# A change to a kernel

A Trainium2 kernel in raw Bass. Each change is traced through the code before it is run; then its result is given, and at the end why.

## The inputs

From the reference program:

~~~python
D_MODEL = 1024
BATCH = 1
SEQ = 128
DEPTH = 1
DEC_BATCH = 1
DEC_SEQ = 1024
PAST_LEN = 128
GRID_W = 64
D_MIX = D_MODEL
D_POOL = D_MIX // 2
POOL_WINDOWS = (2, 4, 8, 16)
POOL_GROUP = D_POOL // len(POOL_WINDOWS)
D_SSM = D_MIX - D_POOL
SSM_P = 16
SSM_G = D_SSM // SSM_P
SSM_N = 64
D_FF = 4 * D_MODEL
EPS = 1e-6
kernel_name = "hybrid_pool_s5_dit_prefix_step"
F32 = jnp.float32
_drawn_inputs = setup_inputs
def setup_inputs(seed: int = 0) -> dict:
    key = jax.random.key(seed)
    ks = iter(jax.random.split(key, 40))
    def nrm(shape, scale):
        return jax.random.normal(next(ks), shape, F32) * scale
    n_idx = jnp.arange(SSM_N, dtype=F32)
    return {
        "x_prompt": nrm((BATCH, SEQ, D_MODEL), 1.0),
        "x_sample": nrm((DEC_BATCH, DEC_SEQ, D_MODEL), 1.0),
        "state_ssm": nrm((DEC_BATCH, DEPTH, 2, SSM_G, SSM_N, 2), 0.3),
        "c": nrm((DEC_BATCH, D_MODEL), 1.0),
        "c_ctx": nrm((D_MODEL,), 1.0),
        "norm_mix": 1.0 + nrm((DEPTH, D_MODEL), 0.02),
        "norm_mlp": 1.0 + nrm((DEPTH, D_MODEL), 0.02),
        "w_ada": nrm((DEPTH, D_MODEL, 6 * D_MODEL), 0.5 * D_MODEL ** -0.5),
        "b_ada": nrm((DEPTH, 6 * D_MODEL), 0.02),
        "w_in": nrm((DEPTH, D_MODEL, D_MIX), D_MODEL ** -0.5),
        "w_out": nrm((DEPTH, D_MIX, D_MODEL), D_MIX ** -0.5),
        "pool_w": nrm((DEPTH, len(POOL_WINDOWS), POOL_GROUP, POOL_GROUP), POOL_GROUP ** -0.5),
        "pool_scale": 1.0 + nrm((DEPTH, D_POOL), 0.1),
        "ssm_a_re": -0.5 + nrm((DEPTH, 2, SSM_G, SSM_N), 0.01),
        "ssm_a_im": math.pi * n_idx + nrm((DEPTH, 2, SSM_G, SSM_N), 0.01),
        "ssm_log_dt": jax.random.uniform(next(ks), (DEPTH, 2, SSM_G), F32,
                                         math.log(1e-3), math.log(1e-1)),
        "ssm_b_re": nrm((DEPTH, 2, SSM_G, SSM_N, SSM_P), (0.5 / SSM_P) ** 0.5),
        "ssm_b_im": nrm((DEPTH, 2, SSM_G, SSM_N, SSM_P), (0.5 / SSM_P) ** 0.5),
        "ssm_c_re": nrm((DEPTH, 2, SSM_G, SSM_P, SSM_N), (0.5 / SSM_N) ** 0.5),
        "ssm_c_im": nrm((DEPTH, 2, SSM_G, SSM_P, SSM_N), (0.5 / SSM_N) ** 0.5),
        "ssm_d": nrm((DEPTH, SSM_G, SSM_P), 1.0),
        "ssm_w_glu": nrm((DEPTH, D_SSM, D_SSM), D_SSM ** -0.5),
        "w_mlp1": nrm((DEPTH, D_MODEL, D_FF), D_MODEL ** -0.5),
        "w_mlp2": nrm((DEPTH, D_FF, D_MODEL), D_FF ** -0.5),
        "norm_out": 1.0 + nrm((D_MODEL,), 0.02),
    }
def setup_inputs(seed=0):
    import zlib
    import numpy as np
    out = dict(_drawn_inputs(seed))
    spreads = {}
    factors = {'state_ssm': 4.738,
     'norm_mix': 3.119,
     'norm_mlp': 6.582,
     'pool_scale': 2.874,
     'ssm_a_re': 4.353,
     'ssm_c_re': 5.579,
     'ssm_c_im': 5.411,
     'norm_out': 2.856}
    for name, (base, spread) in spreads.items():
        noise = np.random.default_rng([zlib.crc32(name.encode()), seed]).standard_normal(out[name].shape)
        drawn = base * np.exp(spread * noise) if base else spread * noise
        out[name] = __import__('jax').numpy.asarray(drawn.astype(out[name].dtype))
    for name, factor in factors.items():
        out[name] = (out[name] * factor).astype(out[name].dtype)
    return out
~~~

## The kernel

This version passes the check below. Parts that the changes do not touch are left out, as marked.

~~~python
import concourse.bass as bass
from concourse import mybir
F32 = mybir.dt.float32
F32R = mybir.dt.float32r
ALU = mybir.AluOpType
ACT = mybir.ActivationFunctionType
P = 128
D = 1024
KB = D // P
LAT, CTX = 1024, 128
T = LAT + CTX
TT = T // P
TG = 384
NG = T // TG
L = 8
CL, CC = LAT // L, CTX // L
CH = CL + CC
G, N, SP = 32, 64, 16
Q = 2 * G
DFF = 4 * D
FC = 256
NFC = DFF // FC
ROWS, GW = 16, 64
# ... lines 24 to 26 left out
PITCH = GW + 8
PADDED = 31 * PITCH + 8
CPAD = CTX + 16
KBYTE = 1024
RESERVED = 16 * KBYTE + 128
def build(nc, x_prompt, x_sample, state_ssm, c, c_ctx, norm_mix, norm_mlp, w_ada, b_ada, w_in, w_out, pool_w,
          pool_scale, ssm_a_re, ssm_a_im, ssm_log_dt, ssm_b_re, ssm_b_im, ssm_c_re, ssm_c_im, ssm_d,
          ssm_w_glu, w_mlp1, w_mlp2, norm_out, inv_count, y_prompt, y_sample, new_state):
    V, S, PE, GP = nc.vector, nc.scalar, nc.tensor, nc.gpsimd
    def at(name, shape, offset, dt=F32):
        return nc.alloc_sbuf_tensor_at(name, list(shape), dt, offset=offset)
    R_X, R_W, R_RAW, R_A, R_U, R_P, R_S, R_C = (RESERVED + k * 512 for k in (0, 144, 208, 240, 304, 340, 376, 395))
    XH = at("x_hi", [P, KB, T], R_X, F32R)
    XL = at("x_lo", [P, KB, T], R_X + 36 * KBYTE, F32R)
# ... lines 41 to 58 stand in the diff
        for x in shape[1:]:
# ... lines 60 to 66 stand in the diff
    SR, SH, C0, NR, DEN, RD = (tiny(n, [Q, N]) for n in ("sine", "half_sine", "cosine", "nom", "den", "rden"))
    M1, M2, M3, M4 = (tiny(f"m{i}", [Q, N]) for i in range(4))
    TAB = tiny("tables", [Q, 4, P])
# ... lines 70 to 77 left out
    PR = at("pow_re", [P, L + 1, Q], R_C + 4096)
    PI = at("pow_im", [P, L + 1, Q], R_C + 6400)
    ID = at("identity", [P, P], R_C + 8704)
# ... lines 81 to 91 stand in the diff
    BIAS2 = [at(f"ada_bias2_{i}", [1, 512], o) for i, o in enumerate((R_X + 70 * KBYTE, R_A, R_A + 30 * KBYTE))]
    C1 = at("c_signed", [P, Q, SP], R_W)
# ... lines 94 to 108 left out
    Y = at("y_chunks", [P, G, CH], R_U)
# ... lines 110 to 123 left out
    HT1 = [at(f"h1_tile{i}", [P, KB, P], o3 + 24 * KBYTE + i * 4 * KBYTE) for i in range(2)]
# ... lines 125 to 129 left out
    BANK = [nc.alloc_psum_tensor(f"bank{i}", [P, 512], F32) for i in range(8)]
    def scratch(name, shape):
        return nc.dram_tensor(name, shape, F32, kind="Internal").ap()
# ... lines 133 to 140 stand in the diff
             "ca", "ca_ready", "sc_p", "sc_r", "sc_h", "cx_h", "gates_w", "bias_even_in", "bias_odd_in", "pw_in",
             "kk_mm", "kk_ready", "loc_in", "yd_w", "yr0", "yr1", "yr2",
# ... lines 143 to 146 left out
    s = type("Sems", (), sem)
# ... lines 148 to 159 stand in the diff
        if w < N_IN:
# ... lines 161 to 163 left out
    in_v = w_in[0].rearrange("(k p) n -> p k n", p=P)
# ... lines 165 to 175 left out
        cols = slice((g + 1) * TG, (g + 2) * TG)
# ... lines 177 to 179 left out
    def turn_banks(t, odd):
        return (BANK[4], BANK[5]) if t % 2 == 0 else (BANK[odd], BANK[odd + 1])
    LAG = 3
# ... lines 183 to 185 left out
    def ctx(buf, lo, hi):
        return buf[:, PADDED + 8 + lo:PADDED + 8 + hi]
# ... lines 188 to 194 stand in the diff
        then(copy(ctx(a_, 0, CTX), POOL[:, gi, LAT:T]))
        first, last = 8 * PITCH + 8, (8 + ROWS - 1) * PITCH + 8 + GW
        for st in range(gi + 1):
            back, ahead = (1, 0) if st == 0 else (1 << (st - 1), 1 << (st - 1))
            ext = w // 2 - (1 << st)
            lo, hi = first - ext, last + ext
# ... lines 201 to 221 left out
    uds = [s.ud_w0, s.ud_w1, s.ud_w2, s.ud_w3]
    @block.sync
    def _(sp):
        def free(n):
            m = n - 4
            if m < 0:
                return
# ... lines 229 to 235 stand in the diff
                sp.wait_ge(s.w_split, N_IN + m - FIRST_GLU + 1)
        def load(n, dst, src):
            free(n)
            sp.dma_start(dst, src).then_inc(raw_in[n % 4], 16)
        def load_ada(n, i):
            part, k = PARTS[i // KB], i % KB
# ... lines 242 to 251 stand in the diff
        for i in range(4):
            load_ada(FIRST_ADA2 + i, N_ADA0 + i)
        for half in range(2):
# ... lines 255 to 258 left out
            for j in range(L):
                dst = U[j * SP:(j + 1) * SP, g0:g0 + 16, :]
# ... lines 261 to 264 left out
        for k, src in enumerate((ssm_c_re, ssm_c_im, ssm_c_re)):
# ... lines 266 to 317 left out
    def _(gp):
# ... lines 319 to 323 left out
        GP.memset(SGN[0:N, :], -1.0).then_inc(s.sgn_ready, 1)
        gp.wait_ge(s.sgn_ready, 1)
        GP.memset(SGN[N:P, :], 1.0).then_inc(s.sgn_ready, 1)
# ... lines 327 to 339 stand in the diff
            for i in range(2):
                GP.memset(PAD[i][:], 0.0).then_inc(s.pad_zero, 1)
                gp.wait_ge(s.pad_zero, 2 * gi + i + 1)
            gp.dma_start(INV[:], inv_count[gi].partition_broadcast(P)).then_inc(s.inv_in, 16)
        gp.wait_ge(s.wbt, 2 * L)
        for gi in range(4):
# ... lines 346 to 390 left out
        with gp.Fori(0, NFC) as ch:
            for i in range(18):
# ... lines 393 to 395 left out
                GP.tensor_tensor(a, a, BT[i % 4][:], ALU.add).then_inc(s.acc, 1)
    @block.scalar
    def _(act):
# ... lines 399 to 414 stand in the diff
        S.activation(SR[:], RT[:], ACT.Sin).then_inc(s.tab_sin, 1)
        S.activation(SH[:], RT[:], ACT.Sin, scale=0.5).then_inc(s.tab_sin, 1)
        def stats(t, src, dump, base):
# ... lines 418 to 440 stand in the diff
                act.wait_ge(s.cx_h, 1)
            elif w < N_IN + 4:
                act.wait_ge(s.mm_act, 84)
            elif w in (N_IN + 6, N_IN + 7):
                act.wait_ge(s.mm_act, A_STRAIGHT)
            else:
# ... lines 447 to 505 stand in the diff
            act.wait_ge(s.mm_act, a + 1)
            src = BANK[a % 4][:, 0:2 * CH].rearrange("p (g c) -> p g c", g=2)
# ... lines 508 to 518 left out
        for b in range(8):
            act.wait_ge(s.c_mm, b + 1)
            src = BANK[6 + b % 2]
            S.activation(C1[:, 8 * b:8 * b + 8, :].rearrange("p q c -> p (q c)"), src[:, 0:P], ACT.Copy, scale=CSG[:])\
             .then_inc(s.c_ready, 1)
# ... lines 524 to 559 stand in the diff
                S.activation(POOL[:, gi, g * TG:(g + 1) * TG], BANK[a % 4][:, 0:TG], ACT.Copy, scale=COL[:, 32 + gi:33 + gi])\
                 .then_inc(s.ev_act, 1)
# ... lines 562 to 590 left out
        for t in range(1, TT + LAG + 1):
            u = t - 1
            if u < TT:
# ... lines 594 to 602 stand in the diff
            if i >= 2:
# ... lines 604 to 607 left out
        def act_chunk(ch, last=False):
# ... lines 609 to 627 left out
    def _(dve):
        count = [0]
        def then(ins):
            count[0] += 1
            ins.then_inc(s.dve, 1)
            dve.wait_ge(s.dve, count[0])
        tt, ts, stt = V.tensor_tensor, V.tensor_scalar, V.scalar_tensor_tensor
        then(V.memset(PR[:, 0, :], 1.0))
        V.memset(PI[:, 0, :], 0.0).then_inc(s.tabs, 1)
        V.memset(EPSB[:], EPS).then_inc(s.tabs, 1)
# ... lines 638 to 644 stand in the diff
        then(ts(KT[:], TH[:], 0.15915494309189535, MAGIC, ALU.mult, ALU.add))
        V.tensor_scalar(KT[:], KT[:], MAGIC, None, ALU.subtract).then_inc(s.tab_th, 1)
# ... lines 647 to 671 left out
        def to_state(d, j0):
            q0 = d * G
            for j in range(j0, j0 + 4):
# ... lines 675 to 683 left out
                dve.wait_ge(s.wbt, d * L + j + 1)
        def normed(t, src, dst, base):
# ... lines 686 to 709 stand in the diff
        then(V.tensor_copy(PI[:, 1, :], tb[:, 1, :]))
# ... lines 711 to 716 left out
        for n in (1, 2, 4):
            br = PR[:, n, :].unsqueeze(1).to_broadcast([P, n, Q])
            bi = PI[:, n, :].unsqueeze(1).to_broadcast([P, n, Q])
            lo, hi = slice(1, n + 1), slice(n + 1, 2 * n + 1)
            then(tt(PR[:, hi, :], PR[:, lo, :], br, ALU.mult))
            then(tt(PT[0][:, 0:n, :], PI[:, lo, :], bi, ALU.mult))
            then(tt(PI[:, hi, :], PR[:, lo, :], bi, ALU.mult))
# ... lines 724 to 730 stand in the diff
        then(tt(TB[:], BY[:], zq(ZS), ALU.mult))
        then(tt(B1[:], B1[:], TB[:], ALU.add))
        then(tt(B2[:], BY[:], zq(ZT), ALU.mult))
# ... lines 734 to 760 stand in the diff
            elif w == 6:
# ... lines 762 to 832 left out
        then(tt(qs[0:N], end[N:P], aqv[N:P], ALU.mult))
# ... lines 834 to 842 stand in the diff
        V.tensor_copy(STO[:], BANK[6][0:Q, 0:P].rearrange("q (r n) -> q n r", r=2)).then_inc(s.fin_ready, 1)
        for g in range(NG):
            cols = slice(g * TG, (g + 1) * TG)
# ... lines 846 to 883 left out
        for t in range(TT + LAG + 1):
# ... lines 885 to 888 left out
            if 0 <= u < TT:
                if u >= 2:
# ... lines 891 to 900 stand in the diff
            dve.wait_ge(s.w_hi, ch * 4 + (w + 1))
            tt(WL[w_slot(w)][:], RAW[n % 4][:], WH[w_slot(w)][:].bitcast(F32), ALU.subtract).then_inc(s.w_split, 1)
        def square(ch, i):
            g, m = i // 2, i % 2
            cols = slice(g * TG, (g + 1) * TG)
# ... lines 906 to 920 left out
        def chunk(ch, last=False):
# ... lines 922 to 942 left out
    def _(pe):
        mm = PE.matmul
        def three(out, stat, mov, first, last):
            (sh_, sl), (mh, ml) = stat, mov
# ... lines 947 to 1011 stand in the diff
                        pe.wait_ge(s.wb_ready, b - 1)
# ... lines 1013 to 1030 left out
        for b in range(8):
            if b == 0:
                pe.wait_ge(s.cs_in, 48)
                pe.wait_ge(s.h_init, 2)
            if b >= 2:
# ... lines 1036 to 1078 stand in the diff
                mm(o[:, 0:112], B1[:, G + g, :], CA[:, G + g, SP:P], start=(i == 0), stop=False, skip_group_check=True)
                mm(o[:, 112:128], B1[:, G + g, :], C1[:, G + g, :], start=False, stop=False, skip_group_check=True)
                mm(o[:, 112:128], B1[:, g, :], C1[:, g, :], start=False, stop=False, skip_group_check=True)
# ... lines 1082 to 1088 stand in the diff
            pe.wait_ge(s.pooled, gi + 1)
            out, src = BANK[a % 4], POOL[:, gi, :]
# ... lines 1091 to 1159 left out
        def hidden(ch, outs):
            for i in outs:
                g, m = i // 2, i % 2
                if i < 4:
# ... lines 1164 to 1170 stand in the diff
                    wl = WL[w][:].rearrange("p (k f) -> p k f", k=4)[:, k % 4, m * P:(m + 1) * P]
                    last = three(BANK[i % 4][:, 0:TG], (wh, wl), (XH[:, k, g * TG:(g + 1) * TG], XL[:, k, g * TG:(g + 1) * TG]),
# ... lines 1173 to 1231 left out
~~~

## The check

Each version is built for the chip and then run in the instruction-level simulator with its race detector on. The run must end, and the outputs must be finite and agree with the reference within bounds. A version can fail by a data race, a semaphore race, a deadlock, NaN or inf, wrong values, a read of memory that it has not written, or a refusal by the build. The simulator fills memory that was never written with NaN and refuses most reads of bytes that still belong to an earlier tile.

## Change 1, to the kernel above

~~~diff
--- before.py
+++ after.py
@@ -41,18 +41,18 @@
     WH = [at(f"w_hi{i}", [P, 1024], R_W + i * 8 * KBYTE, F32R) for i in range(4)]
     WL = [at(f"w_lo{i}", [P, 1024], R_W + i * 8 * KBYTE + 4 * KBYTE, F32R) for i in range(4)]
     RAW = [at(f"raw{i}", [P, 1024], R_RAW + i * 4 * KBYTE) for i in range(4)]
-    XS = [at(f"x_tile{i}", [P, D], R_W + (16 + 4 * i) * KBYTE if i < 2 else R_A + 4 * (i - 1) * KBYTE) for i in range(TT)]
+    XS = [at(f"x_tile{i}", [P, D], R_X + 4 * i * KBYTE) for i in range(TT)]
+    XT = at("x_turned", [P, KB, T], R_X + 36 * KBYTE)
+    WIN = [at(f"w_in_first{i}", [P, 1024], R_W + (16 + 4 * i) * KBYTE) for i in range(2)]
     B2 = at("b_bar_turned", [P, Q, SP], R_W + 24 * KBYTE)
     WB = at("to_state", [P, Q, P], R_A)
-    SQ0 = at("square_dump0", [P, D], R_A)
-    HT0 = [at(f"h_tile{i}", [P, KB, P], R_S + i * 4 * KBYTE) for i in range(2)]
+    SQ0 = at("square_dump0", [P, D], R_P + 8 * KBYTE)
+    BR = at("b_rows", [Q, 3, N * SP], R_A)
     PROJ = [at(f"proj{i}", [P, T], R_U + 9 * KBYTE + i * 4608) for i in range(2)]
     POOL = at("pool_in", [P, 4, T], R_P)
     U = at("u_chunks", [P, G, CH], R_U)
     BX = at("b_re_im", [P, Q, SP], R_P)
     BY = at("b_im_re", [P, Q, SP], R_P + 4 * KBYTE)
-    ROW0 = at("ada_row0", [2, 512], R_P + 8 * KBYTE)
-    BIAS0 = at("ada_bias0", [1, 2048], R_P + 10 * KBYTE)
     small = [R_U]
     def tiny(name, shape):
         n = 4
@@ -60,7 +60,7 @@
             n *= x
         small[0] += (n + 31) // 32 * 32
         return at(name, shape, small[0] - (n + 31) // 32 * 32)
-    VEC = tiny("vector_rows", [36, P])
+    VEC = tiny("vector_rows", [84, P])
     LDT = tiny("log_dt", [Q, 1])
     DT = tiny("dt", [Q, 1])
     AR, AI, EX, TH, KT, RT = (tiny(n, [Q, N]) for n in ("a_re", "a_im", "growth", "angle", "turns", "rest"))
@@ -81,11 +81,11 @@
     AQ = at("a8_im_signed", [P, Q], R_C + 9216)
     FIN = at("ctx_final", [P, Q], R_C + 9472)
     ADA = [at(f"ada_cols{i}", [P, 2, KB], R_C + 9728 + 64 * i) for i in range(4)]
-    COL = at("vector_cols", [P, 36], R_C + 9984)
-    EPSB = at("eps", [P, 1], R_C + 10144)
-    CSG = at("c_sign", [P, 1], R_C + 10176)
-    ONE = at("ones", [1, 2], R_C + 10208)
-    STAT = [at(f"stat{i}", [P, TT], R_C + 10240 + 64 * i) for i in range(3)]
+    COL = at("vector_cols", [P, 84], R_C + 9984)
+    EPSB = at("eps", [P, 1], R_C + 10336)
+    CSG = at("c_sign", [P, 1], R_C + 10368)
+    ONE = at("ones", [1, 2], R_C + 10400)
+    STAT = [at(f"stat{i}", [P, TT], R_C + 10432 + 64 * i) for i in range(3)]
     H = at("states", [P, 2, G, CH], R_X)
     CA = at("from_state", [P, Q, P], R_X + 36 * KBYTE)
     ROW2 = at("ada_row2", [2, 512], R_X + 68 * KBYTE)
@@ -133,8 +133,8 @@
     UD, YD = scratch("u_rows", (512, T)), scratch("ssm_rows", (512, T))
     GD = scratch("gates", (2, 2, D))
     names = ["raw0", "raw1", "raw2", "raw3", "ada_used", "w_hi", "w_split", "mm_act", "mm_dve", "ev_act",
-             "ev_dve", "vec_in", "dtab_in", "b_in", "bias0_in", "xt0", "xt1", "xt2", "xt3", "xt4", "xt5", "xt6", "xt7", "xt8", "id_ready", "id_zero", "sgn_ready",
-             "dve", "pe_small", "col_ready", "silu_done", "ada_mm", "row_ready", "ada_cols",
+             "ev_dve", "vec_in", "dtab_in", "b_in", "br_in", "b_turn", "b_re_out", "b_im_out", "win_in", "xt_a", "xt_d", "h0_aff_a", "h0_aff_d", "h0_hi", "h0_lo", "xt0", "xt1", "xt2", "xt3", "xt4", "xt5", "xt6", "xt7", "xt8", "id_ready", "id_zero", "sgn_ready",
+             "dve", "pe_small", "col_ready", "silu_done", "ada_mm", "row_ready",
              "tab_dt", "tab_e", "tab_th", "tab_sin", "wbt", "wbt_mm", "wb_ready", "sq", "root", "xn", "tr", "aff_d", "aff_a",
              "h_hi", "h_lo", "ud_w0", "ud_w1", "ud_w2", "ud_w3", "u_in0", "u_in1", "st_in",
              "cs_in", "inv_in", "dd_in", "dd_ready", "c_mm", "c_ready", "h0_mm", "h_init", "pad_zero", "pooled",
@@ -148,12 +148,22 @@
     x_in = [s.xt0, s.xt1, s.xt2, s.xt3, s.xt4, s.xt5, s.xt6, s.xt7, s.xt8]
     N_ADA0, N_IN, N_ADA2, N_GLU, N_OUT = 16, 8, 32, 2, 8
     FIRST_IN = N_ADA0
-    FIRST_ADA2 = FIRST_IN + N_IN
+    FIRST_ADA2 = FIRST_IN + N_IN - 2
     FIRST_GLU = FIRST_ADA2 + N_ADA2
     FIRST_OUT = FIRST_GLU + N_GLU
     FIRST_MLP = FIRST_OUT + N_OUT
     raw_in = [s.raw0, s.raw1, s.raw2, s.raw3]
     PARTS = [1, 0, 2, 3, 4, 5]
+    B_ROW = 36
+    IN_ORDER = [(0, 0), (1, 0), (0, 1), (1, 1), (0, 2), (1, 2)] + [(mb, g) for mb in range(2, KB) for g in range(NG)]
+    IN_DONE = [5, 6] + [3 * (mb + 1) for mb in range(2, KB)]
+    AFF0 = [4, 8, 16]
+    def cond_cols(g):
+        return [(0, g * TG, (g + 1) * TG)] if g < 2 else [(0, 2 * TG, LAT), (1, LAT, T)]
+    def b_cols(part):
+        return COL[:, B_ROW + KB * part:B_ROW + KB * (part + 1)]
+    def in_raw(w):
+        return WIN[w][:] if w < 2 else RAW[(FIRST_IN + w - 2) % 4][:]
     def raw_landed(eng, n):
         eng.wait_ge(raw_in[n % 4], 16 * (n // 4 + 1))
     def w_slot(w):
@@ -188,7 +198,7 @@
     def pool_window(dve, tt, then, copy, gi):
         w = 2 << gi
         dve.wait_ge(s.pad_zero, 2 * gi + 2)
-        dve.wait_ge(s.ev_act, 3 * gi + 3)
+        dve.wait_ge(s.ev_act, IN_DONE[gi])
         a_, b_ = PAD
         lat_in = POOL[:, gi, 0:LAT].rearrange("p (r c) -> p r c", c=GW)
         then(copy(grid(a_, 0, ROWS), lat_in))
@@ -229,7 +239,7 @@
             if m < FIRST_IN:
                 sp.wait_ge(s.ada_used, m + 1)
             elif m < FIRST_ADA2:
-                sp.wait_ge(s.w_split, m - FIRST_IN + 1)
+                sp.wait_ge(s.w_split, m - FIRST_IN + 3)
             elif m < FIRST_GLU:
                 sp.wait_ge(s.ada_used, N_ADA0 + m - FIRST_ADA2 + 1)
             else:
@@ -242,10 +252,11 @@
             load(n, RAW[n % 4][:], ada_v[:, k, part * D:(part + 1) * D])
         for i, (v, n) in enumerate(((c[0], 8), (c_ctx, 8), (norm_mix[0], 8), (norm_mlp[0], 8), (pool_scale[0], 4))):
             sp.dma_start(VEC[8 * i:8 * i + n, :], v.rearrange("(k p) -> k p", p=P)).then_inc(s.vec_in, 16)
+        sp.dma_start(VEC[B_ROW:B_ROW + 6 * KB, :], b_ada[0].rearrange("(k p) -> k p", p=P)).then_inc(s.vec_in, 16)
         for i in range(N_ADA0):
             load_ada(i, i)
-        for i in range(N_IN):
-            n = FIRST_IN + i
+        for i in range(2, N_IN):
+            n = FIRST_IN + i - 2
             load(n, RAW[n % 4][:].rearrange("p (k f) -> p k f", k=KB), in_v[:, :, i * P:(i + 1) * P])
         sp.wait_ge(s.wbt, 2 * L)
         sp.dma_start(ST[:].rearrange("q n r -> q (n r)"), state_ssm[0, 0].rearrange("d g n r -> (d g) (n r)")).then_inc(s.st_in, 16)
@@ -327,13 +338,13 @@
         gp.wait_ge(s.sgn_ready, 2)
         GP.memset(ONE[:], 1.0).then_inc(s.sgn_ready, 1)
         for t in range(TT):
-            if t:
-                gp.wait_ge(s.ada_used, t)
             if t < L:
                 gp.dma_start(XS[t][:], xs_v[:, t, :]).then_inc(x_in[t], 16)
             else:
                 for j in range(L):
                     gp.dma_start(XS[t][j * CC:(j + 1) * CC, :], xp_v[j]).then_inc(x_in[t], 16)
+        for w in range(2):
+            gp.dma_start(WIN[w][:].rearrange("p (k f) -> p k f", k=KB), in_v[:, :, w * P:(w + 1) * P]).then_inc(s.win_in, 16)
         def window_setup(gi):
             if gi:
                 gp.wait_ge(s.pooled, gi)
@@ -399,16 +410,17 @@
         act.dma_start(LDT[:], ssm_log_dt[0].rearrange("d g -> (d g)").unsqueeze(1)).then_inc(s.dtab_in, 16)
         act.dma_start(AR[:], ssm_a_re[0].rearrange("d g n -> (d g) n")).then_inc(s.dtab_in, 16)
         act.dma_start(AI[:], ssm_a_im[0].rearrange("d g n -> (d g) n")).then_inc(s.dtab_in, 16)
-        for k in range(2):
-            part = PARTS[k]
-            act.dma_start(BIAS0[:, k * D:(k + 1) * D], b_ada[:, part * D:(part + 1) * D]).then_inc(s.bias0_in, 16)
-        for dst, top, bot in ((BX, ssm_b_re, ssm_b_im), (BY, ssm_b_im, ssm_b_re)):
-            act.dma_start(dst[0:N], top[0].rearrange("d g n p -> n (d g) p")).then_inc(s.b_in, 16)
-            act.dma_start(dst[N:P], bot[0].rearrange("d g n p -> n (d g) p")).then_inc(s.b_in, 16)
+        for k, v in enumerate((ssm_b_re, ssm_b_im, ssm_b_re)):
+            act.dma_start(BR[:, k, :], v[0].rearrange("d g n p -> (d g) (n p)")).then_inc(s.br_in, 16)
         act.wait_ge(s.col_ready, 1)
         S.activation(COL[:, 0:16], COL[:, 0:16], ACT.Silu).then_inc(s.silu_done, 1)
         act.wait_ge(s.dtab_in, 48)
         S.activation(DT[:], LDT[:], ACT.Exp).then_inc(s.tab_dt, 1)
+        for k, (dst, done) in enumerate(((BX, s.b_re_out), (BY, s.b_im_out))):
+            act.wait_ge(s.b_turn, k + 1)
+            for hf in range(2):
+                S.activation(dst[:, :, 8 * hf:8 * hf + 8].rearrange("n q p -> n p q"),
+                             BANK[2 * k + hf][:].rearrange("n (p q) -> n p q", q=Q), ACT.Copy).then_inc(done, 1)
         act.wait_ge(s.tab_th, 1)
         S.activation(EX[:], M1[:], ACT.Exp).then_inc(s.tab_e, 1)
         act.wait_ge(s.tab_th, 2)
@@ -418,23 +430,45 @@
             S.activation(dump, src, ACT.Square, accum_out=STAT[0][:, t:t + 1]).then_inc(s.sq, 1)
             act.wait_ge(s.sq, base + t + 1)
             S.activation(STAT[1][:, t:t + 1], STAT[0][:, t:t + 1], ACT.Sqrt, bias=EPSB[:], scale=1.0 / D).then_inc(s.root, 1)
-        def affine(t, ht, ada, base):
+        def evict(t):
+            act.wait_ge(s.tr, t + 1)
+            S.activation(XT[:, 4:KB, t * P:(t + 1) * P], turn_banks(t, 2)[1][:].rearrange("p (k c) -> p k c", k=4), ACT.Copy)\
+             .then_inc(s.xt_a, 1)
+        def affine0(g):
+            for k in range(4, KB):
+                for cond, lo, hi in cond_cols(g):
+                    S.activation(XT[:, k, lo:hi], XT[:, k, lo:hi], ACT.Identity,
+                                 scale=ADA[0][:, cond, k:k + 1], bias=ADA[1][:, cond, k:k + 1]).then_inc(s.h0_aff_a, 1)
+        def round_hi0(g, hf):
+            if hf == 0:
+                act.wait_ge(s.h0_aff_d, AFF0[g])
+            else:
+                act.wait_ge(s.h0_aff_a, AFF0[g])
+            cols = slice(g * TG, (g + 1) * TG)
+            S.activation(XH[:, 4 * hf:4 * hf + 4, cols], XT[:, 4 * hf:4 * hf + 4, cols], ACT.Copy).then_inc(s.h0_hi, 1)
+        def affine(t):
             cond = 0 if t < L else 1
-            act.wait_ge(s.tr, base + t + 1)
-            if base + t >= 2:
-                act.wait_ge(s.h_lo, base + t - 1)
+            act.wait_ge(s.tr, TT + t + 1)
+            if t >= 2:
+                act.wait_ge(s.h_lo, t - 1)
             for k in range(4, KB):
-                S.activation(ht[t % 2][:, k, :], turn_banks(t, 6 if base else 2)[1][:, (k - 4) * P:(k - 3) * P], ACT.Identity,
-                             scale=ADA[ada][:, cond, k:k + 1], bias=ADA[ada + 1][:, cond, k:k + 1]).then_inc(s.aff_a, 1)
-        def round_hi(t, ht, base):
-            act.wait_ge(s.aff_a, 4 * (base + t + 1))
-            act.wait_ge(s.aff_d, 4 * (base + t + 1))
-            S.activation(XH[:, :, t * P:(t + 1) * P], ht[t % 2][:], ACT.Copy).then_inc(s.h_hi, 1)
+                S.activation(HT1[t % 2][:, k, :], turn_banks(t, 6)[1][:, (k - 4) * P:(k - 3) * P], ACT.Identity,
+                             scale=ADA[2][:, cond, k:k + 1], bias=ADA[3][:, cond, k:k + 1]).then_inc(s.aff_a, 1)
+        def round_hi(t):
+            act.wait_ge(s.aff_a, 4 * (t + 1))
+            act.wait_ge(s.aff_d, 4 * (t + 1))
+            S.activation(XH[:, :, t * P:(t + 1) * P], HT1[t % 2][:], ACT.Copy).then_inc(s.h_hi, 1)
+        def split_in(w):
+            if w < 2:
+                act.wait_ge(s.win_in, 16 * 2)
+            else:
+                raw_landed(act, FIRST_IN + w - 2)
+                act.wait_ge(s.mm_act, IN_DONE[w - 2])
+            S.activation(WH[w % 2][:], in_raw(w), ACT.Copy).then_inc(s.w_hi, 1)
         def split_hi(w, n):
             raw_landed(act, n)
             if w < N_IN:
-                if w >= 2:
-                    act.wait_ge(s.mm_act, 3 * (w - 1))
+                raise ValueError(w)
             elif w == N_IN:
                 act.wait_ge(s.mm_act, 68)
             elif w == N_IN + 1:
@@ -447,59 +481,52 @@
                 act.wait_ge(s.mm_dve, 18 * max((w - N_IN - 4) // 2, 1))
             S.activation(WH[w_slot(w)][:], RAW[n % 4][:], ACT.Copy).then_inc(s.w_hi, 1)
         act.wait_ge(s.tabs, 2)
-        for t in range(TT):
-            act.wait_ge(x_in[t], 16 if t < L else 16 * L)
-            stats(t, XS[t][:], SQ0[:], 0)
-        n_row = 0
-        for part in range(2):
+        for t in range(TT + 2):
+            if t < TT:
+                act.wait_ge(x_in[t], 16 if t < L else 16 * L)
+                stats(t, XS[t][:], SQ0[:], 0)
+            if t >= 2:
+                evict(t - 2)
+        for w in range(2):
+            split_in(w)
+        act.wait_ge(s.ada0, 2)
+        for g in range(NG):
+            affine0(g)
             for hf in range(2):
-                act.wait_ge(s.ada_mm, part + 1)
-                if n_row:
-                    act.wait_ge(s.ada_cols, n_row)
-                S.activation(ROW0[:], BANK[2 * part + hf][0:2, :], ACT.Copy).then_inc(s.row_ready, 1)
-                n_row += 1
-        act.wait_ge(s.ada0, 2)
-        affine(0, HT0, 0, 0)
-        for t in range(TT):
-            if t + 1 < TT:
-                affine(t + 1, HT0, 0, 0)
-            round_hi(t, HT0, 0)
-            if t < 2:
-                split_hi(t, FIRST_IN + t)
+                round_hi0(g, hf)
         uds = [s.ud_w0, s.ud_w1, s.ud_w2, s.ud_w3]
-        a = 0
-        for mb in range(KB):
-            for g in range(NG):
-                act.wait_ge(s.mm_act, a + 1)
-                src = BANK[a % 4][:, 0:TG]
-                if mb < 4:
-                    if a == 0:
-                        act.wait_ge(s.tabs, 4)
-                    dst = POOL[:, mb, :]
-                    dl = dst[:, 0:LAT].rearrange("p (c j) -> p j c", j=L)
-                    if g < 2:
-                        S.activation(dl[:, 3 * g:3 * g + 3, :], src.rearrange("p (j c) -> p j c", c=CL), ACT.Copy).then_inc(s.ev_act, 1)
-                    else:
-                        S.activation(dl[:, 6:8, :], src[:, 0:256].rearrange("p (j c) -> p j c", c=CL), ACT.Copy).then_inc(s.acts, 1)
-                        S.activation(dst[:, LAT:T].rearrange("p (c j) -> p j c", j=L),
-                                     src[:, 256:384].rearrange("p (j c) -> p j c", c=CC), ACT.Copy).then_inc(s.ev_act, 1)
+        for a, (mb, g) in enumerate(IN_ORDER):
+            act.wait_ge(s.mm_act, a + 1)
+            src = BANK[a % 4][:, 0:TG]
+            if mb < 4:
+                if a == 0:
+                    act.wait_ge(s.tabs, 4)
+                dst = POOL[:, mb, :]
+                dl = dst[:, 0:LAT].rearrange("p (c j) -> p j c", j=L)
+                if g < 2:
+                    S.activation(dl[:, 3 * g:3 * g + 3, :], src.rearrange("p (j c) -> p j c", c=CL), ACT.Copy).then_inc(s.ev_act, 1)
                 else:
-                    if mb >= 6:
-                        act.wait_ge(uds[mb - 6], 16)
-                    if a == 12:
-                        act.wait_ge(s.wbt, 2 * L)
-                    S.activation(PROJ[mb % 2][:, g * TG:(g + 1) * TG], src, ACT.Copy).then_inc(s.ev_act, 1)
-                a += 1
-            if mb >= 4:
-                act.wait_ge(s.ev_act, a)
-                act.dma_start(UD[(mb - 4) * P:(mb - 3) * P, :], PROJ[mb % 2][:]).then_inc(uds[mb - 4], 16)
-            if mb == 4:
-                for b in range(16):
-                    act.wait_ge(s.wbt_mm, b + 1)
-                    S.activation(WB[:, 4 * b:4 * b + 4, :].rearrange("p q c -> p (q c)"), BANK[6 + b % 2][:], ACT.Copy)\
-                     .then_inc(s.wb_ready, 1)
-            if mb + 2 < KB:
-                split_hi(mb + 2, FIRST_IN + mb + 2)
+                    S.activation(dl[:, 6:8, :], src[:, 0:256].rearrange("p (j c) -> p j c", c=CL), ACT.Copy).then_inc(s.acts, 1)
+                    S.activation(dst[:, LAT:T].rearrange("p (c j) -> p j c", j=L),
+                                 src[:, 256:384].rearrange("p (j c) -> p j c", c=CC), ACT.Copy).then_inc(s.ev_act, 1)
+            else:
+                if mb >= 6:
+                    act.wait_ge(uds[mb - 6], 16)
+                if a == 12:
+                    act.wait_ge(s.wbt, 2 * L)
+                S.activation(PROJ[mb % 2][:, g * TG:(g + 1) * TG], src, ACT.Copy).then_inc(s.ev_act, 1)
+            if g == NG - 1:
+                if mb >= 4:
+                    act.wait_ge(s.ev_act, a + 1)
+                    act.dma_start(UD[(mb - 4) * P:(mb - 3) * P, :], PROJ[mb % 2][:]).then_inc(uds[mb - 4], 16)
+                if mb == 4:
+                    for b in range(16):
+                        act.wait_ge(s.wbt_mm, b + 1)
+                        S.activation(WB[:, 4 * b:4 * b + 4, :].rearrange("p q c -> p (q c)"), BANK[6 + b % 2][:], ACT.Copy)\
+                         .then_inc(s.wb_ready, 1)
+                if mb + 2 < KB:
+                    split_in(mb + 2)
+        a = len(IN_ORDER)
         act.wait_ge(s.mm_act, 24)
         for b in range(32):
             g0, d = 2 * (b // 2), b % 2
@@ -524,36 +551,33 @@
             S.activation(C2[:, 8 * b:8 * b + 8, :].rearrange("p q c -> p (q c)"), src[:, P:2 * P], ACT.Copy, scale=-1.0)\
              .then_inc(s.c_ready, 1)
         def load_bias(k):
-            if k == 7:
-                act.wait_ge(s.ca_ready, 2 * L)
             act.dma_start(bias_row(k)[:], b_ada[:, 2 * D + 512 * k:2 * D + 512 * (k + 1)])\
                .then_inc(s.bias_odd_in if k % 2 else s.bias_even_in, 16)
-        for k in range(2):
-            load_bias(k)
-        def ada_row(k):
-            part, hf = k // 2, k % 2
-            act.wait_ge(s.ada_mm, 3 + k)
-            if k + 2 < 8:
-                load_bias(k + 2)
-            if k in (1, 2, 7):
-                act.wait_ge(s.gates_w, {1: 16, 2: 32, 7: 48}[k])
+        def gate_row(i, k):
+            act.wait_ge(s.ada_mm, i + 1)
+            if i:
+                act.wait_ge(s.gates_w, 16 * i)
             S.activation(ROW2[:], BANK[4 + k % 2][0:2, :], ACT.Copy).then_inc(s.row_ready, 1)
-            if part in (0, 3):
-                act.wait_ge(s.row_ready, 5 + k)
-                act.dma_start(GD[part // 3, :, hf * 512:hf * 512 + 512], ROW2[:]).then_inc(s.gates_w, 16)
-            else:
-                act.wait_ge(s.ada_cols, 3 + k)
-                cols = BANK[7][:, 64 + 8 * (k % 4):72 + 8 * (k % 4)].rearrange("p (k a) -> p a k", a=2)
-                dst = ADA[3 if part == 1 else 2][:, :, 4 * hf:4 * hf + 4]
-                S.activation(dst, cols, ACT.Copy).then_inc(s.acts, 1)
-        for k in range(6):
-            ada_row(k)
+            act.wait_ge(s.row_ready, i + 1)
+            act.dma_start(GD[k // 6, :, k % 2 * 512:k % 2 * 512 + 512], ROW2[:]).then_inc(s.gates_w, 16)
+        def ada_cols(i, dst):
+            act.wait_ge(s.ada_used, N_ADA0 + (2 + i) * KB)
+            S.activation(dst[:], BANK[4 + i][:, 0:2 * KB].rearrange("p (k a) -> p a k", a=2), ACT.Copy).then_inc(s.acts, 1)
+        load_bias(0)
+        load_bias(1)
+        gate_row(0, 0)
+        load_bias(6)
+        gate_row(1, 1)
+        ada_cols(0, ADA[3])
+        ada_cols(1, ADA[2])
+        act.wait_ge(s.ca_ready, 2 * L)
+        load_bias(7)
         for b in range(16):
             act.wait_ge(s.kk_mm, b + 1)
             S.activation(KK[:, 2 * b:2 * b + 2].rearrange("p g e c -> p (g e c)"), BANK[6 + b % 2][0:SP, 0:480], ACT.Copy)\
              .then_inc(s.kk_ready, 1)
-        for k in range(6, 8):
-            ada_row(k)
+        gate_row(2, 6)
+        gate_row(3, 7)
         for gi in range(4):
             act.wait_ge(s.mm_act, a + NG)
             for g in range(NG):
@@ -594,9 +618,9 @@
                 act.wait_ge(s.acc, B_STRAIGHT - 18 + 2 * (u + 1))
                 stats(u, ACC[:, u, :], SQ1[:], TT)
             if LAG <= t < TT + LAG:
-                affine(t - LAG, HT1, 2, TT)
+                affine(t - LAG)
             if t > LAG:
-                round_hi(t - LAG - 1, HT1, TT)
+                round_hi(t - LAG - 1)
         def w_hi_loop(ch, i, ahead):
             w, n = W1 + i + 4 * ahead, FIRST_MLP + i + 4 * ahead
             act.wait_ge(raw_in[n % 4], ch * 16 + 16 * (n // 4 + 1))
@@ -638,7 +662,7 @@
         then(V.memset(CSG[0:N, :], 1.0))
         then(V.memset(CSG[N:P, :], -1.0))
         dve.wait_ge(s.pe_small, 1)
-        V.tensor_copy(COL[:], BANK[7][:, 0:36]).then_inc(s.col_ready, 1)
+        V.tensor_copy(COL[:], BANK[7][:, 0:84]).then_inc(s.col_ready, 1)
         dve.wait_ge(s.tab_dt, 1)
         then(ts(M1[:], AR[:], DT[:], None, ALU.mult))
         then(ts(TH[:], AI[:], DT[:], None, ALU.mult))
@@ -686,24 +710,46 @@
             dve.wait_ge(s.root, base + t + 1)
             then(V.reciprocal(STAT[2][:, t:t + 1], STAT[1][:, t:t + 1]))
             ts(dst, src, STAT[2][:, t:t + 1], None, ALU.mult).then_inc(s.xn, 1)
-        def affine(t, ht, ada, base):
+        def evict(t):
+            dve.wait_ge(s.tr, t + 1)
+            V.tensor_copy(XT[:, 0:4, t * P:(t + 1) * P], turn_banks(t, 2)[0][:].rearrange("p (k c) -> p k c", k=4)).then_inc(s.xt_d, 1)
+        def affine0(g):
+            for k in range(4):
+                for cond, lo, hi in cond_cols(g):
+                    ts(XT[:, k, lo:hi], XT[:, k, lo:hi], ADA[0][:, cond, k:k + 1], ADA[1][:, cond, k:k + 1],
+                       ALU.mult, ALU.add).then_inc(s.h0_aff_d, 1)
+        def round_lo0(g, hf):
+            dve.wait_ge(s.h0_hi, 2 * g + hf + 1)
+            cols = slice(g * TG, (g + 1) * TG)
+            tt(XL[:, 4 * hf:4 * hf + 4, cols], XT[:, 4 * hf:4 * hf + 4, cols], XH[:, 4 * hf:4 * hf + 4, cols].bitcast(F32),
+               ALU.subtract).then_inc(s.h0_lo, 1)
+        def affine(t):
             cond = 0 if t < L else 1
-            dve.wait_ge(s.tr, base + t + 1)
-            if base + t >= 2:
-                dve.wait_ge(s.h_lo, base + t - 1)
+            dve.wait_ge(s.tr, TT + t + 1)
+            if t >= 2:
+                dve.wait_ge(s.h_lo, t - 1)
             for k in range(4):
-                ts(ht[t % 2][:, k, :], turn_banks(t, 6 if base else 2)[0][:, k * P:(k + 1) * P], ADA[ada][:, cond, k:k + 1],
-                   ADA[ada + 1][:, cond, k:k + 1], ALU.mult, ALU.add).then_inc(s.aff_d, 1)
-        def round_lo(t, ht, base):
-            dve.wait_ge(s.h_hi, base + t + 1)
-            tt(XL[:, :, t * P:(t + 1) * P], ht[t % 2][:], XH[:, :, t * P:(t + 1) * P].bitcast(F32), ALU.subtract).then_inc(s.h_lo, 1)
+                ts(HT1[t % 2][:, k, :], turn_banks(t, 6)[0][:, k * P:(k + 1) * P], ADA[2][:, cond, k:k + 1],
+                   ADA[3][:, cond, k:k + 1], ALU.mult, ALU.add).then_inc(s.aff_d, 1)
+        def round_lo(t):
+            dve.wait_ge(s.h_hi, t + 1)
+            tt(XL[:, :, t * P:(t + 1) * P], HT1[t % 2][:], XH[:, :, t * P:(t + 1) * P].bitcast(F32), ALU.subtract).then_inc(s.h_lo, 1)
+        def split_in(w):
+            dve.wait_ge(s.w_hi, w + 1)
+            tt(WL[w % 2][:], in_raw(w), WH[w % 2][:].bitcast(F32), ALU.subtract).then_inc(s.w_split, 1)
         def split_lo(w, n):
             dve.wait_ge(s.w_hi, w + 1)
             tt(WL[w_slot(w)][:], RAW[n % 4][:], WH[w_slot(w)][:].bitcast(F32), ALU.subtract).then_inc(s.w_split, 1)
-        def ada_scale(dst, cols, norm, hf):
+        def ada_part(dst, cols, part):
+            then(tt(dst[:], cols, b_cols(part).unsqueeze(1).to_broadcast([P, 2, KB]), ALU.add))
+        def ada_scale(dst, norm):
             for cond in range(2):
-                then(stt(dst[:, cond, 4 * hf:4 * hf + 4], cols[:, cond, :], 1.0,
-                         COL[:, norm + 4 * hf:norm + 4 * hf + 4], ALU.add, ALU.mult))
+                then(stt(dst[:, cond, :], dst[:, cond, :], 1.0, COL[:, norm:norm + KB], ALU.add, ALU.mult))
+        for t in range(TT + 1):
+            if t < TT:
+                normed(t, XS[t][:], XS[t][:], 0)
+            if t:
+                evict(t - 1)
         dve.wait_ge(s.pe_small, 2)
         tb = BANK[6][:, 0:4 * Q].rearrange("p (i q) -> p i q", i=4)
         then(V.tensor_copy(PR[:, 1, :], tb[:, 0, :]))
@@ -724,7 +770,8 @@
             then(tt(PT[1][:, 0:n, :], PI[:, lo, :], br, ALU.mult))
             then(tt(PR[:, hi, :], PR[:, hi, :], PT[0][:, 0:n, :], ALU.subtract))
             then(tt(PI[:, hi, :], PI[:, hi, :], PT[1][:, 0:n, :], ALU.add))
-        dve.wait_ge(s.b_in, 64)
+        dve.wait_ge(s.b_re_out, 2)
+        dve.wait_ge(s.b_im_out, 2)
         def zq(z):
             return z[:].unsqueeze(2).to_broadcast([P, Q, SP])
         then(tt(B1[:], BX[:], zq(ZR), ALU.mult))
@@ -734,27 +781,25 @@
         then(tt(TB[:], BX[:], zq(ZU), ALU.mult))
         tt(B2[:], B2[:], TB[:], ALU.add).then_inc(s.tabs, 1)
         dve.wait_ge(s.tabs, 4)
-        for t in range(TT):
-            normed(t, XS[t][:], XS[t][:], 0)
-        dve.wait_ge(s.ada_cols, 4)
-        for k in range(4):
-            cols = BANK[7][:, 64 + 8 * k:72 + 8 * k].rearrange("p (k a) -> p a k", a=2)
-            if k < 2:
-                ada_scale(ADA[0], cols, 16, k)
-            else:
-                V.tensor_copy(ADA[1][:, :, 4 * (k - 2):4 * (k - 2) + 4], cols).then_inc(s.ada0, 1)
+        for w in range(2):
+            split_in(w)
+        dve.wait_ge(s.ada_used, N_ADA0)
+        cols = [BANK[7][:, 96 + 16 * i:112 + 16 * i].rearrange("p (k a) -> p a k", a=2) for i in range(2)]
+        ada_part(ADA[0], cols[0], PARTS[0])
+        ada_part(ADA[1], cols[1], PARTS[1])
+        for cond in range(2):
+            stt(ADA[0][:, cond, :], ADA[0][:, cond, :], 1.0, COL[:, 16:16 + KB], ALU.add, ALU.mult).then_inc(s.ada0, 1)
         dve.wait_ge(s.ada0, 2)
-        affine(0, HT0, 0, 0)
-        for t in range(TT):
-            if t + 1 < TT:
-                affine(t + 1, HT0, 0, 0)
-            round_lo(t, HT0, 0)
-            if t < 2:
-                split_lo(t, FIRST_IN + t)
+        affine0(0)
+        for g in range(NG):
+            if g + 1 < NG:
+                affine0(g + 1)
+            for hf in range(2):
+                round_lo0(g, hf)
         for w in range(2, N_IN):
             if w < 6:
                 to_state((w - 2) // 2, w % 2 * 4)
-            split_lo(w, FIRST_IN + w)
+            split_in(w)
             if w == 5:
                 pool_window(dve, tt, then, V.tensor_copy, 0)
                 pool_window(dve, tt, then, V.tensor_copy, 1)
@@ -834,9 +879,10 @@
         then(tt(qs[N:P], end[0:N], aqv[0:N], ALU.mult))
         then(tt(fin, fin, ps, ALU.add))
         tt(fin, fin, qs, ALU.add).then_inc(s.cx_h, 1)
-        dve.wait_ge(s.acts, 4 + 64 + 4)
-        for cond in range(2):
-            then(stt(ADA[2][:, cond, :], ADA[2][:, cond, :], 1.0, COL[:, 24:32], ALU.add, ALU.mult))
+        dve.wait_ge(s.acts, 4 + 64 + 2)
+        ada_part(ADA[3], ADA[3][:], 3)
+        ada_part(ADA[2], ADA[2][:], 4)
+        ada_scale(ADA[2], 24)
         for w in range(2):
             split_lo(N_IN + w, FIRST_GLU + w)
         dve.wait_ge(s.fin_mm, 1)
@@ -891,10 +937,10 @@
                     dve.wait_ge(s.tr, TT + u - 1)
                 normed(u, ACC[:, u, :], XN[u % 2][:], TT)
             if LAG <= t < TT + LAG:
-                affine(t - LAG, HT1, 2, TT)
+                affine(t - LAG)
             if t > LAG:
-                round_lo(t - LAG - 1, HT1, TT)
-        dve.wait_ge(s.h_lo, 2 * TT)
+                round_lo(t - LAG - 1)
+        dve.wait_ge(s.h_lo, TT)
         dve.wait_ge(s.acc, B_STRAIGHT)
         def lo_loop(ch, i, ahead):
             w, n = W1 + i + 4 * ahead, FIRST_MLP + i + 4 * ahead
@@ -947,65 +993,71 @@
             mm(out, sh_, mh, start=first, stop=False)
             mm(out, sh_, ml, start=False, stop=False)
             return mm(out, sl, mh, start=False, stop=last)
-        pe.wait_ge(s.vec_in, 80)
+        pe.wait_ge(s.vec_in, 96)
         pe.wait_ge(s.id_ready, 1)
-        PE.transpose(BANK[7][:, 0:36], VEC[:], ID[0:36, 0:36]).then_inc(s.pe_small, 1)
-        def ada_unit(n, banks, k):
+        PE.transpose(BANK[7][:, 0:84], VEC[:], ID[0:84, 0:84]).then_inc(s.pe_small, 1)
+        pe.wait_ge(s.br_in, 48)
+        br = BR[:].rearrange("q r (n p) -> q (r n) p", p=SP)
+        for k in range(2):
+            for p in range(SP):
+                last = PE.transpose(BANK[2 * k + p // 8][:, p % 8 * Q:p % 8 * Q + Q], br[:, k * N:k * N + P, p], ID[0:Q, 0:Q])
+            last.then_inc(s.b_turn, 1)
+        def ada_cols(n, out, k, first):
             raw_landed(pe, n)
             cv = COL[:, 0:16].rearrange("p (a k) -> p a k", a=2)[:, :, k]
-            for hf in range(2):
-                last = mm(BANK[banks[hf]][0:2, :], cv, RAW[n % 4][:, hf * 512:hf * 512 + 512], start=(k == 0), stop=False)
+            for c in range(KB):
+                last = mm(out[:, 2 * c:2 * c + 2], RAW[n % 4][:, c * P:(c + 1) * P], cv, start=(first and k == 0 and c == 0), stop=(k == KB - 1),
+                          skip_group_check=True)
             last.then_inc(s.ada_used, 1)
-        pe.wait_ge(s.silu_done, 1)
-        pe.wait_ge(s.bias0_in, 32)
-        pe.wait_ge(s.sgn_ready, 3)
-        for part in range(2):
-            for k in range(KB):
-                ada_unit(part * KB + k, (2 * part, 2 * part + 1), k)
-            for hf in range(2):
-                last = mm(BANK[2 * part + hf][0:2, :], ONE[:], BIAS0[:, part * D + hf * 512:part * D + hf * 512 + 512],
-                          start=False, stop=True)
-            last.then_inc(s.ada_mm, 1)
-            if part == 0:
-                pe.wait_ge(s.tabs, 3)
-                for i in range(4):
-                    last = PE.transpose(BANK[6][:, i * Q:(i + 1) * Q], TAB[:, i, :], ID[0:Q, 0:Q])
-                last.then_inc(s.pe_small, 1)
-        for k in range(4):
-            pe.wait_ge(s.row_ready, k + 1)
-            for i in range(4):
-                last = PE.transpose(BANK[7][:, 64 + 8 * k + 2 * i:66 + 8 * k + 2 * i], ROW0[:, i * P:(i + 1) * P], ID[0:2, 0:2])
-            last.then_inc(s.ada_cols, 1)
         def turn_tile(t, src, base):
             pe.wait_ge(s.xn, base + t + 1)
-            if t >= 2:
-                pe.wait_ge(s.aff_d, 4 * (base + t - 1))
-                pe.wait_ge(s.aff_a, 4 * (base + t - 1))
+            if base == 0:
+                if t == 1:
+                    pe.wait_ge(s.b_im_out, 2)
+                if t >= 2:
+                    pe.wait_ge(s.xt_a, t - 1)
+                    pe.wait_ge(s.xt_d, t - 1)
+            elif t >= 2:
+                pe.wait_ge(s.aff_d, 4 * (t - 1))
+                pe.wait_ge(s.aff_a, 4 * (t - 1))
             for k in range(KB):
                 last = PE.transpose(turn_banks(t, 6 if base else 2)[k // 4][:, (k % 4) * P:(k % 4 + 1) * P], src[:, k * P:(k + 1) * P], ID[:])
             last.then_inc(s.tr, 1)
-        for t in range(TT):
-            turn_tile(t, XS[t], 0)
+        pe.wait_ge(s.silu_done, 1)
+        for k in range(KB):
+            ada_cols(k, BANK[7][:, 96:112], k, True)
+        pe.wait_ge(s.ada_used, KB)
+        pe.wait_ge(s.tabs, 3)
+        for i in range(4):
+            last = PE.transpose(BANK[6][:, i * Q:(i + 1) * Q], TAB[:, i, :], ID[0:Q, 0:Q])
+        last.then_inc(s.pe_small, 1)
+        for k in range(KB):
+            ada_cols(KB + k, BANK[7][:, 112:128], k, False)
+            turn_tile(k, XS[k], 0)
+        turn_tile(TT - 1, XS[TT - 1], 0)
         a = 0
         def bank_free(a):
             if a >= 4:
                 pe.wait_ge(s.ev_act, a - 3)
+            elif a < 2:
+                pe.wait_ge(s.b_re_out, 2)
             else:
-                pe.wait_ge(s.row_ready, a + 1)
-        for mb in range(KB):
-            pe.wait_ge(s.w_split, mb + 1)
+                pe.wait_ge(s.xt_a, TT)
+                pe.wait_ge(s.xt_d, TT)
+        for mb, g in IN_ORDER:
+            if g == 0:
+                pe.wait_ge(s.w_split, mb + 1)
             wh = WH[mb % 2][:].rearrange("p (k f) -> p k f", k=KB)
             wl = WL[mb % 2][:].rearrange("p (k f) -> p k f", k=KB)
-            for g in range(NG):
-                if mb == 0:
-                    pe.wait_ge(s.h_lo, 3 * (g + 1))
-                bank_free(a)
-                for k in range(KB):
-                    last = three(BANK[a % 4][:, 0:TG], (wh[:, k], wl[:, k]),
-                                 (XH[:, k, g * TG:(g + 1) * TG], XL[:, k, g * TG:(g + 1) * TG]), k == 0, k == KB - 1)
-                last.then_inc(s.mm_act, 1)
-                a += 1
-            if mb == 4:
+            bank_free(a)
+            for k in range(KB):
+                if mb == 0 and k % 4 == 0:
+                    pe.wait_ge(s.h0_lo, 2 * g + k // 4 + 1)
+                last = three(BANK[a % 4][:, 0:TG], (wh[:, k], wl[:, k]),
+                             (XH[:, k, g * TG:(g + 1) * TG], XL[:, k, g * TG:(g + 1) * TG]), k == 0, k == KB - 1)
+            last.then_inc(s.mm_act, 1)
+            a += 1
+            if (mb, g) == (4, NG - 1):
                 pe.wait_ge(s.wbt, 16)
                 for b in range(16):
                     if b >= 2:
@@ -1036,43 +1088,31 @@
                 pe.wait_ge(s.c_ready, 2 * (b - 1))
             PE.transpose(BANK[6 + b % 2][:, 0:P], CS[:, b, 0:2, :].rearrange("p k n -> p (k n)"), ID[:])
             PE.transpose(BANK[6 + b % 2][:, P:2 * P], CS[:, b, 1:3, :].rearrange("p k n -> p (k n)"), ID[:]).then_inc(s.c_mm, 1)
-        def ada_part(part):
+        def gate_part(i, part):
             for k in range(KB):
                 n = FIRST_ADA2 + part * KB + k
                 raw_landed(pe, n)
-                if k == 0:
-                    if part:
-                        pe.wait_ge(s.row_ready, 4 + 2 * part)
-                    else:
-                        pe.wait_ge(s.aff_a, 4 * TT)
-                        pe.wait_ge(s.aff_d, 4 * TT)
                 cv = COL[:, 0:16].rearrange("p (a k) -> p a k", a=2)[:, :, k]
                 for hf in range(2):
                     last = mm(BANK[4 + hf][0:2, :], cv, RAW[n % 4][:, hf * 512:hf * 512 + 512], start=(k == 0), stop=False)
                 last.then_inc(s.ada_used, 1)
             for hf in range(2):
-                pe.wait_ge(s.bias_odd_in if hf else s.bias_even_in, 16 * (part + 1))
+                pe.wait_ge(s.bias_odd_in if hf else s.bias_even_in, 16 * (i + 1))
                 mm(BANK[4 + hf][0:2, :], ONE[:], bias_row(2 * part + hf)[:], start=False, stop=True).then_inc(s.ada_mm, 1)
-                if part in (1, 2):
-                    k_ = 2 * part + hf
-                    pe.wait_ge(s.row_ready, 5 + k_)
-                    if k_ == 2:
-                        pe.wait_ge(s.c_ready, 16)
-                    else:
-                        pe.wait_ge(s.acts, 68 + k_ - 2)
-                    for i in range(4):
-                        o = 64 + 8 * (k_ % 4) + 2 * i
-                        last = PE.transpose(BANK[7][:, o:o + 2], ROW2[:, i * P:(i + 1) * P], ID[0:2, 0:2])
-                    last.then_inc(s.ada_cols, 1)
-        for part in range(3):
-            ada_part(part)
+        pe.wait_ge(s.xt_a, TT)
+        pe.wait_ge(s.xt_d, TT)
+        gate_part(0, 0)
+        pe.wait_ge(s.row_ready, 2)
+        for i in range(2):
+            for k in range(KB):
+                ada_cols(FIRST_ADA2 + (1 + i) * KB + k, BANK[4 + i], k, True)
         pe.wait_ge(s.ca_ready, 16)
         pe.wait_ge(s.dd_ready, 1)
         for b in range(16):
             if b >= 2:
                 pe.wait_ge(s.kk_ready, b - 1)
             else:
-                pe.wait_ge(s.acts, 72)
+                pe.wait_ge(s.c_ready, 16)
             for i in range(2):
                 g = 2 * b + i
                 o = BANK[6 + b % 2][0:SP, i * 240:(i + 1) * 240]
@@ -1082,7 +1122,8 @@
                 mm(o[:, 112:128], ID[0:SP, 0:SP], DD[:, g, :], start=False, stop=True, skip_group_check=True)
                 last = mm(o[:, 128:240], B1[:, g, :], CA[:, g, 0:112], start=False, stop=True, skip_group_check=True)
             last.then_inc(s.kk_mm, 1)
-        ada_part(3)
+        pe.wait_ge(s.acts, 4 + 64 + 2)
+        gate_part(1, 3)
         def channel_map(i, a):
             gi, g = i // NG, i % NG
             bank_free(a)
@@ -1164,7 +1205,7 @@
                     pe.wait_ge(s.ev_dve, ch * 18 + (B_STRAIGHT - 3 + i))
                 else:
                     pe.wait_ge(s.ev_act, ch * 6 + (A_STRAIGHT + i - 3))
-                pe.wait_ge(s.h_lo, TT + 3 * (g + 1))
+                pe.wait_ge(s.h_lo, 3 * (g + 1))
                 for k in range(KB):
                     w = w_slot(W1 + k // 4)
                     wh = WH[w][:].rearrange("p (k f) -> p k f", k=4)[:, k % 4, m * P:(m + 1) * P]
~~~

### Trace

1. The diff in its order.
- Layout: `XS` goes to R_X+4i KiB, new `XT` to R_X+36 KiB, `WIN` to R_W+16/20 KiB, `SQ0` to R_P+8 KiB, `BR` to R_A. `HT0`, `ROW0` and `BIAS0` go. `VEC` and `COL` grow to 84; `EPSB`, `CSG`, `ONE` and `STAT` shift.
- Semaphores: `br_in`, `b_turn`, `b_re_out`, `b_im_out`, `win_in`, `xt_a/d` and the `h0_*` set come; `bias0_in` and `ada_cols` go. FIRST_ADA2 becomes 22; `IN_ORDER` and `IN_DONE` are new.
- SP: `b_ada` rows into `VEC`; w_in loads start at block 2. GP: `ada_used` pacing removed, `WIN` loads added.
- ACT and DVE: B copied out of PSUM, tiles evicted to `XT`, affine in place, hi/lo splits per group, ada as columns. PE: B transposes, `ada_cols`, interleaved turns, `IN_ORDER`, `gate_part`.

2. Space. R_C = 395*512 + 16512 = 218752. `COL` takes 9984 to 10320, `EPSB` 10336, `CSG` 10368, `ONE` 10400 to 10408. `STAT[2]` starts at 10560 and ends at 10596, so absolute 229348 against 224 KiB = 229376. It fits. `VEC` keeps its 512 bytes per partition. Lines 70-77 and 94-108 are left out, so temporaries there cannot be checked against the new early use of R_X.

3. `XT` and `XL` share bytes, as do `XS` and `XH`. Can `XH` overwrite an unread `XS`? The first `round_hi0` follows ACT `evict(8)`, which waits `tr` 9, so every transpose of `XS` has ended. `XL = XT - XH` runs at identical addresses element by element, after `h0_hi` 2g+hf+1, hence after ACT read `XT`.

4. B path. `BR[:, k, :]` holds re, im, re. `br[:, k*N:k*N+P, p]` with k=0 takes re then im, with k=1 im then re, at a step of 16 elements. Output p goes to bank 2k+p//8, columns p%8*64, filling 512. ACT waits `b_turn` 1, then 2, and writes `BX` and `BY` with (p q) order matched on both sides. Top half of `BX` is re, of `BY` im, as the removed DMAs had it. DVE waits both out-semaphores at 2.

5. Turns. Tile 0 uses banks 4/5, tile 1 banks 2/3 after `b_im_out` 2, tile 2 banks 4/5 after `xt_a` and `xt_d` 1, tile 8 after 7. ACT reads banks 5/3, DVE 4/2, so no bank is shared. Deadlock? ACT trip t does stats(t), then evict(t-2), needing `tr` t-1; PE tile t-2 needs `xn` t-1 and `xt_a` t-3, all from earlier trips. DVE normed(t) needs `root` t+1, then evict(t-1) needs `tr` t. PE first needs `tabs` 3, which belongs to the table code before the DVE loop (its lines are left out). No cycle.

6. Does ACT `affine0(0)` read `XT` that its own `evict(7)` and `evict(8)` have not finished writing? There is no wait on `xt_a` there, and the Trainium skill's Vector page warns that engine order alone does not make such a read safe. ACT waits `ada0` 2; DVE raises that after `split_in`, which waits `w_hi` 2, and those increments come from ACT instructions behind `evict(8)`. The skill's PSUM page makes the ScalarE queue strict FIFO and an instruction's increment fire on completion. The printed `ev_act` wait covering the earlier `acts` write rests on the same order. The gap is covered by `w_hi` then `ada0`.

7. Affine counts: DVE raises 4, 4, 8, totals 4, 8, 16, equal to `AFF0`; ACT the same. `h0_hi` and `h0_lo` go 1 to 6. PE waits `2*g + k//4 + 1`: for g=0 1 then 2, for g=2 5 then 6. Block 1 follows block 0 of the same g on PE, so its operands are ready.

8. ada columns. Each chunk multiplies RAW [128,128] by the two condition columns into [128,2]. Only k=0, c=0 of the first group starts; it clears bank 7's bits, later columns overwrite once, then accumulate. The second group at 112:128 finds clear bits and overwrites, which is the idiom the skill's PSUM page gives. `COL` was copied out before `silu_done`, hence before these writes. DVE waits `ada_used` 16 and adds the bias, one PSUM input. PARTS 1 and 0 go to `ADA[0]` and `ADA[1]`.

9. First projection. `IN_ORDER` indices: block 0 ends at 4, block 1 at 5, blocks 2..7 at 8, 11, ..., 23; `IN_DONE` = 5, 6, 9, ..., 24. `split_in(2)` is called at index 4 and waits `mm_act` 5. `pool_window(0)` waits `ev_act` 5, which covers indices 0, 2, 4. Banks 0/1 wait `b_re_out` 2; 2/3 wait `xt_a` and `xt_d` 9. Index 12 is still (4,0).

10. RAW ring: w=2 is n=16. n=20 frees m=16 at `w_split` 3, which is w=2. n=26 frees m=22 at `ada_used` 17. n=57 frees m=53 at 48, the full total. MLP uses go through FIRST_MLP = 64, printed symbolically.

11. Removed wait: `pe.wait_ge(s.sgn_ready, 3)` guarded `ONE`, still read by `gate_part`. Does another chain order it? PAD memsets stand after the `ONE` memset in GP order; `pool_window(0)` on DVE waits `pad_zero` 2 at w=5, then `split_in(6)` raises `w_split` 7, for which PE waits at block 6. That precedes `gate_part`. `ONE` lies on partition 0, core 0, which does its share of each instruction in order, so a completed PAD memset implies `ONE` written. Removed `bias0_in` has no remaining reader.

12. Gates. `gate_part(0,0)` gives `ada_mm` 1, 2; rows wait 1, 2 and `gates_w` 16. PE waits `row_ready` 2 before reusing banks 4/5. `ada_used` reaches 32 and 40, as ACT's `ada_cols` waits. `acts` becomes 70 where 72 stood, two writes fewer. DVE adds parts 3 and 4, then scales `ADA[2]`. `load_bias(6)` comes after `ada_mm` 1, so row 0's slot has been read if it is shared (`bias_row` is left out). Even and odd bias counts are 16 then 32. `load_bias(7)` still follows `ca_ready`. PE takes `acts` 70 before `gate_part(1,3)`, and rows 2 and 3 wait `ada_mm` 3, 4. The `kk` loop's first two trips wait `c_ready` 16, which drains banks 6/7; bank 7 no longer carries ada columns.

13. Second norm: `tr` stays based on TT, `aff` and `h_lo` now count from 0; waits 4(t+1), t-1, `h_lo` 9 and 3(g+1) match. The dropped waits for tiles 0 and 1 named first-phase splits that ended long before.

14. Weighing: no certain fault on the printed lines. The riskiest accesses are ACT's in-place read of `XT`, closed by `split_in`'s `w_hi` wait before `ada0`, and the unguarded `ONE`, closed through `pad_zero` and `w_split` 7. What remains is a possible overlap between the new early R_X use and unseen temporaries. A pass is forecast.

Verdict before the run: it passes the check (chance of passing: 77 in 100).

### Result

The version passed the check. It also gave the right result on a Trainium2 chip.

## Why change 1 passed

A near version deadlocked:

~~~text
DeadlockException: Deadlock detected!
simulate(): machine quiescent with 40 timeline(s) still parked — deadlock:
  core 0 I-1628: parked on SemWait { wait: SyncWait { sync_type: semaphore, id: 153, ant_name: Some("tr"), wait_mode: sem_ge_imm, wait_value: Some(17), wait_reg: None }, receive_overhead_ns: 4 }
  core 0 I-3258: parked on SemWait { wait: SyncWait { sync_type: semaphore, id: 153, ant_name: Some("tr"), wait_mode: sem_ge_imm, wait_value: Some(17), wait_reg: None }, receive_overhead_ns: 11 }
[cut]
~~~

From that version to this one:

~~~diff
--- before.py
+++ after.py
@@ -1206,5 +1206,5 @@
                 else:
                     pe.wait_ge(s.ev_act, ch * 6 + (A_STRAIGHT + i - 3))
-                pe.wait_ge(s.h_lo, TT + 3 * (g + 1))
+                pe.wait_ge(s.h_lo, 3 * (g + 1))
                 for k in range(KB):
                     w = w_slot(W1 + k // 4)
~~~

The easiest place to break is a renumbered semaphore. `h_lo` used to count both phases. The first phase now uses `h0_lo`, so `h_lo` rises only in the second phase's `round_lo(t)`, once for each of `TT` = 9 tiles, and ends at 9. The waits follow: `t - 1` in `affine`, `dve.wait_ge(s.h_lo, TT)`, and in `hidden` `pe.wait_ge(s.h_lo, 3 * (g + 1))`, which asks for 3, 6 and 9.

The near version kept `TT + 3 * (g + 1)`, that is 12, 15 and 18. A count that ends at 9 never meets 12.

The printed part of the message names only waits for `tr` at 17. `tr` still counts both phases, so 17 is `TT + t + 1` with t = 7. The two printed instructions are likely `affine(7)` on ACT and on DVE. By then `round_lo(0)` to `round_lo(5)` have been issued, so `h_lo` can reach 6, enough for g = 0 and 1 in the passing version.

PE, likely parked at 12 inside `hidden` before turning tile 7, is not in the printed part of the message, and the calls on PE are left out. The one-line difference ties the deadlock to that wait. The rule, a wait may not exceed the sum of its increments, comes from the code; the message shows the stop.

The trace in hindsight. The forecast was right. Step 13 decided it: it restarts `h_lo` at 0 and checks "h_lo 9 and 3(g+1) match", which is the near version's fault. It does not work out that the old form would ask for 12 against a total of 9.

Step 6 pairs the wrong accesses. `affine0(0)` reads columns 0 to 383 of `XT`, which are tiles 0 to 2, while `evict(7)` and `evict(8)` write tiles 7 and 8, which only `affine0(2)` reads. The `w_hi` and `ada0` waits stand before all three calls, so they cover the right pairs too.

Step 2 (unseen temporaries), step 5 (the unseen third `tabs` increment) and step 12 (`bias_row`) rest on left-out lines. The simulator's pass answers those doubts for the simulator; the right result on the chip shows only that its run was not spoiled by them.

To carry over. When a semaphore that counted two phases is split so that one phase gets its own, recount the remaining total and compare every wait on the old name with it, including waits in distant consumers such as `hidden`.
